# A change to a kernel

A Trainium2 kernel in Tile. Each change is traced through the code before it is run; then its result is given, and at the end why.

## The inputs

From the reference program:

~~~python
D_MODEL = 1024
BATCH = 1
SEQ = 4096
DEPTH = 1
N_META = 16
GRID_W = 64
HEAD_DIM = 64
N_Q_HEADS = 8
N_KV_HEADS = 2
GQA_GROUP = N_Q_HEADS // N_KV_HEADS
ATTN_WIDTH = N_Q_HEADS * HEAD_DIM
KV_WIDTH = N_KV_HEADS * HEAD_DIM
FOURIER_GROUPS = 8
FOURIER_GROUP_DIM = 64
FOURIER_WIDTH = FOURIER_GROUPS * FOURIER_GROUP_DIM
MIX_WIDTH = FOURIER_WIDTH + ATTN_WIDTH
IN_WIDTH = 2 * FOURIER_WIDTH + ATTN_WIDTH + 2 * KV_WIDTH + ATTN_WIDTH
SPLIT_POINTS = (FOURIER_WIDTH, 2 * FOURIER_WIDTH, 2 * FOURIER_WIDTH + ATTN_WIDTH,
                2 * FOURIER_WIDTH + ATTN_WIDTH + KV_WIDTH,
                2 * FOURIER_WIDTH + ATTN_WIDTH + 2 * KV_WIDTH)
Q_BLOCK = 128
ROPE_THETA = 10000.0
AXIS_ROT_DIM = HEAD_DIM // 2
AXIS_N_FREQ = AXIS_ROT_DIM // 2
EPS = 1e-6
kernel_name = "hymba_fnet_axial_gqa_encoder"
_drawn_inputs = setup_inputs
def setup_inputs(seed: int = 0) -> dict:
    key = jax.random.key(seed)
    ks = jax.random.split(key, 10)
    f32 = jnp.float32
    x = jax.random.normal(ks[0], (BATCH, SEQ, D_MODEL), f32)
    meta_tokens = jax.random.normal(ks[1], (N_META, D_MODEL), f32)
    norm_g = 1.0 + 0.05 * jax.random.normal(ks[2], (DEPTH, D_MODEL), f32)
    w_in = jax.random.normal(ks[3], (DEPTH, D_MODEL, IN_WIDTH), f32) * D_MODEL ** -0.5
    w_fmix = jax.random.normal(ks[4], (DEPTH, FOURIER_GROUPS, FOURIER_GROUP_DIM, FOURIER_GROUP_DIM), f32) * FOURIER_GROUP_DIM ** -0.5
    b_fmix = 0.02 * jax.random.normal(ks[5], (DEPTH, FOURIER_GROUPS, FOURIER_GROUP_DIM), f32)
    q_norm_g = 1.0 + 0.05 * jax.random.normal(ks[6], (DEPTH, HEAD_DIM), f32)
    k_norm_g = 1.0 + 0.05 * jax.random.normal(ks[7], (DEPTH, HEAD_DIM), f32)
    w_out = jax.random.normal(ks[8], (DEPTH, MIX_WIDTH, D_MODEL), f32) * MIX_WIDTH ** -0.5
    final_g = 1.0 + 0.05 * jax.random.normal(ks[9], (D_MODEL,), f32)
    return {"x": x, "meta_tokens": meta_tokens, "norm_g": norm_g, "w_in": w_in,
            "w_fmix": w_fmix, "b_fmix": b_fmix, "q_norm_g": q_norm_g, "k_norm_g": k_norm_g,
            "w_out": w_out, "final_g": final_g}
def setup_inputs(seed=0):
    import zlib
    import numpy as np
    out = dict(_drawn_inputs(seed))
    spreads = {}
    factors = {'meta_tokens': 3.13, 'norm_g': 2.687, 'b_fmix': 6.819, 'q_norm_g': 8.0, 'k_norm_g': 8.0}
    for name, (base, spread) in spreads.items():
        noise = np.random.default_rng([zlib.crc32(name.encode()), seed]).standard_normal(out[name].shape)
        drawn = base * np.exp(spread * noise) if base else spread * noise
        out[name] = __import__('jax').numpy.asarray(drawn.astype(out[name].dtype))
    for name, factor in factors.items():
        out[name] = (out[name] * factor).astype(out[name].dtype)
    return out
~~~

## The kernel

This version passes the check below. Parts that the changes do not touch are left out, as marked.

~~~python
from contextlib import ExitStack
import numpy as np
import concourse.bass as bass
import concourse.tile as tile
from concourse import mybir
from concourse.masks import make_identity
F32 = mybir.dt.float32
F16 = mybir.dt.float16
BF16 = mybir.dt.bfloat16
I32 = mybir.dt.int32
AF = mybir.ActivationFunctionType
ALU = mybir.AluOpType
AX = mybir.AxisListType
PSUM = bass.MemoryType.PSUM
DRAM = bass.MemoryType.DRAM
P = 128
D = 1024
ND = 8
# ... lines 19 to 21 left out
NT = 32
HD = 64
NH = 8
NC_, NS_ = 264, 248
# ... lines 26 to 29 left out
WS = 64.0
# ... lines 31 to 35 left out
def emit(tc, a):
    nc = tc.nc
    V, S, T, G = nc.vector, nc.scalar, nc.tensor, nc.gpsimd
    dma = nc.sync.dma_start
    top = ExitStack()
    with top:
        top.enter_context(tc.manual_schedule())
        def pool(st, name, bufs=1, space=None):
            kw = {} if space is None else {"space": space}
            return st.enter_context(tc.tile_pool(name=name, bufs=bufs, **kw))
        dr = pool(top, "dr", 1, DRAM)
        q_d = dr.tile([NT, P, NH, P], F16, name="q_d")
# ... lines 48 to 65 left out
        sh1, sh2 = pool(top, "sh1"), pool(top, "sh2", 2)
# ... lines 67 to 80 left out
        kk = []
        def k_load(runs):
            if not kk:
                kk.append(sh1.tile([P, NT + 1, 2, P], F16, tag="k", name="K0"))
# ... lines 85 to 88 left out
        ld = dict(kk=kk, k_load=k_load, sh1=sh1, sh2=sh2, acs=acs, acs_load=acs_load, cts=cts, ct_load=ct_load)
        phase_a(tc, a, pool, mm3, id16, id32, dict(
            q_d=q_d, k_d=k_d, v_d=v_d, fg_d=fg_d, ag_d=ag_d, r_d=r_d, acs_d=acs_d, ge_d=ge_d, wo_d=wo_d, ld=ld))
        phase_b(tc, a, pool, mm3, id32, id16, dict(
            q_d=q_d, k_d=k_d, v_d=v_d, fg_d=fg_d, ag_d=ag_d, mf_d=mf_d, wo_d=wo_d, ld=ld))
def phase_a(tc, a, pool, mm3, id16, id32, sc):
    nc = tc.nc
    V, S, T, G = nc.vector, nc.scalar, nc.tensor, nc.gpsimd
    dma, adma = nc.sync.dma_start, nc.scalar.dma_start
    q_d, k_d, v_d, fg_d, ag_d, r_d, acs_d, ge_d, wo_d, ld = (
        sc[n] for n in ("q_d", "k_d", "v_d", "fg_d", "ag_d", "r_d", "acs_d", "ge_d", "wo_d", "ld"))
    order = [NT, 0, 31, 15, 16, 14]
# ... lines 101 to 103 left out
        groups.append([t for t in dict.fromkeys(need) if t not in order])
# ... lines 105 to 107 left out
    with ExitStack() as st:
        wp = pool(st, "wa")
        w1 = pool(st, "a1", 1)
        w2 = pool(st, "a2", 2)
        sm = pool(st, "as", 3)
        pp = pool(st, "pp", 4, PSUM)
        pt = pool(st, "pt", 2, PSUM)
        pf = pool(st, "pf", 2, PSUM)
        wh = wp.tile([P, ND, NW], F16, name="wh")
        wl = wp.tile([P, ND, NW], F16, name="wl")
        wcs = ld["sh1"].tile([P, 2, ND, 512], F16, tag="w", name="wcs")
# ... lines 119 to 137 left out
        room = ld["sh1"].tile([P, 4, D], F32, tag="k", name="room")
# ... lines 139 to 163 left out
        def stat_store(ts):
            c0, m = pos[ts[0]], len(ts)
            ps = pt.tile([P, 512], F32, tag="pt", name="pr")
# ... lines 167 to 179 left out
        def weff(c, hf):
            wt = wts[c]
            ps = pf.tile([P, 512], F32, tag="pf", name="pw")
# ... lines 183 to 222 left out
        def xsplit(t):
# ... lines 224 to 226 left out
            S.activation(xh[:, :, :n], xt[:, :, :n], AF.Copy)
            G.tensor_tensor(out=xl[:, :, :n], in0=xt[:, :, :n], in1=xh[:, :, :n], op=ALU.subtract)
            tab = w2.tile([P, 2, 2, HD], F32, tag="tab", name="tab")
            G.tensor_tensor(out=tab[:n], in0=gt[:n], in1=cs[:n].unsqueeze(1).broadcast_to([n, 2, 2, HD]),
                            op=ALU.mult)
            xs[t] = [n, xh, xl, tab]
        def proj(t, c0, c1):
            n, xh, xl, _ = xs[t]
            ps = pp.tile([P, 512], F32, tag="pp", name="ps")
            o = ps[:n, :c1 - c0]
            for d in range(ND):
                T.matmul(o, xh[:, d, :n], wh[:, d, c0:c1], start=d == 0, stop=False)
                T.matmul(o, xh[:, d, :n], wl[:, d, c0:c1], start=False, stop=False)
                if c0:
                    T.matmul(o, xl[:, d, :n], wh[:, d, c0:c1], start=False, stop=d == ND - 1)
            for d in range(ND if c0 else 0, ND):
                T.matmul(o, xl[:, d, :n], wh[:, d, c0:c1], start=False, stop=d == ND - 1)
            return o
        live = {}
        def rot(t, src, lo, hi, w):
            n, m, tab, z = xs[t][0], hi - lo, xs[t][3], live[t]
            lo, hi = lo - z["o"], hi - z["o"]
            V.tensor_tensor(out=z["t1"][:n, lo:hi], in0=src,
                            in1=tab[:n, w, 0].unsqueeze(1).broadcast_to([n, m, HD]), op=ALU.mult)
            V.tensor_tensor(out=z["t2"][:n, lo:hi].rearrange("p h (i two)->p h i two", two=2),
                            in0=src.rearrange("p h (i two)->p h i two", two=2)[:, :, :, ::-1],
                            in1=tab[:n, w, 1].rearrange("p (i two)->p i two", two=2).unsqueeze(1)
                            .broadcast_to([n, m, HD // 2, 2]), op=ALU.mult)
        def tile_kv(t):
# ... lines 256 to 264 left out
            S.activation(z["sq"][:n, 8 - o:10 - o], kp, AF.Square, scale=rt)
            vs = w2.tile([P, 2, HD], F32, tag="vs", name="vs")
            S.activation(vs[:n], kvp[:, P:].rearrange("p (h c)->p h c", c=HD), AF.Copy, scale=rt)
            vst = vsb[pos[t] % 3]
            S.activation(vst[:n, :, 0:64], vs[:n], AF.Copy)
            G.tensor_tensor(out=vst[:n, :, 65:129], in0=vs[:n], in1=vst[:n, :, 0:64], op=ALU.subtract)
            store(v_d[t, :n], vst[:n])
            rot(t, kp, 8, 10, 1)
        def tile_q(t):
            n = xs[t][0]
            qp = proj(t, 256, 768).rearrange("p (h c)->p h c", c=HD)
            S.activation(live[t]["sq"][:n, 0:8], qp, AF.Square, scale=rw[:n, pos[t]:pos[t] + 1])
            rot(t, qp, 0, 8, 0)
        def tile_norm(t):
            n, z = xs[t][0], live[t]
            h0 = 0 if t < NT else 8
            ssq = sm.tile([P, 10], F32, tag="ssq", name="ssq")
            rq = sm.tile([P, 10], F32, tag="rq", name="rq")
            t1, t2 = z["t1"][:n], z["t2"][:n]
            G.tensor_tensor(out=t1, in0=t1, in1=t2, op=ALU.add)
            V.tensor_reduce(ssq[:n, h0:], z["sq"][:n], axis=AX.X, op=ALU.add)
            V.tensor_scalar(out=ssq[:n, h0:], in0=ssq[:n, h0:], scalar1=1.0 / HD, scalar2=EPS,
                            op0=ALU.mult, op1=ALU.add)
# ... lines 288 to 290 left out
            G.tensor_tensor(out=t1, in0=t1, in1=rq[:n, h0:].unsqueeze(2).broadcast_to([n, 10 - h0, HD]),
                            op=ALU.mult)
        def tile_gate(t, c0, dst):
            ps = proj(t, c0, c0 + 512)
            go = w2.tile([P, 512], F32, tag=f"g{c0}", name=f"g{c0}")
            S.activation(go, ps, AF.Silu, scale=rw[:, pos[t]:pos[t] + 1])
            adma(dst[t * P:(t + 1) * P], go)
        def tile_stack(t):
            n, qn, ks = xs[t][0], live[t]["t1"], ksb[pos[t] % 2]
            kn = qn[:n, 8 - live[t]["o"]:]
            if t < NT:
                qs = live[t]["qs"] = w2.tile([P, NH, 2, HD], F16, tag="qs", name="qs")
                S.activation(qs[:, :, 0], qn[:, 0:8], AF.Copy)
                V.tensor_tensor(out=qs[:, :, 1], in0=qn[:, 0:8], in1=qs[:, :, 0], op=ALU.subtract)
            S.activation(ks[:n, :, 0, 0], kn, AF.Copy)
            S.activation(ks[:n, :, 0, 1], kn, AF.Copy)
            V.tensor_tensor(out=ks[:n, :, 1, 0], in0=kn, in1=ks[:n, :, 0, 0], op=ALU.subtract)
        def tile_tr(t):
            n, ks = xs.pop(t)[0], ksb[pos[t] % 2]
            z = live.pop(t)
            kt = pt.tile([P, 8, P], F16, tag="pt", name="kt")
            for i in range(4):
                T.transpose(kt[:, i, :n], ks[:n, i // 2, i % 2].rearrange("p a b->p (a b)"), id16[:n, :n])
# ... lines 314 to 316 left out
            if t < NT:
                qt = pt.tile([P, 8, P], F16, tag="pt", name="qt")
                for h in range(NH):
                    T.transpose(qt[:, (h % 2) * 4 + h // 2], z["qs"][:, h].rearrange("p a b->p (a b)"), id16)
                qo = w2.tile([P, NH, P], F16, tag="qo", name="qo")
                S.activation(qo, qt, AF.Copy)
                adma(q_d[t], qo)
        fst = {}
        def first(i):
            return i * P + (0 if i < 4 else 5) if i < 8 else 4 * P
        def fold_load(i, k):
            n = P if i < 8 else NTAIL
            if k == 0:
                fst["rb", i] = w1.tile([P, 4, P], F32, tag="rb", name="rb")
            if k == 0 or i == 0:
                b = first(i)
                for s, o in enumerate((b, L - b - n + 1, HALF + b, HALF - b - n + 1)):
                    if i or s // 2 == k:
                        dma(fst["rb", i][:, s, :n], r_d[0:1, o:o + n].broadcast_to([P, n]))
            sg = ld["sh2"].tile([P, 2, ND, P], F32, tag="c", name="sg")
            dma(sg[:, :, :, :n], a["fx"][i, k] if i < 8 else a["ft"][k])
            fst["sg", i, k] = sg
        def fold_scale(i, k, e):
            n = P if i < 8 else NTAIL
            sg = fst["sg", i, k]
            rr = fst["rb", i][:, 2 * k + e, :n]
            if e == (0 if 4 <= i < 8 else 1):
                rr = rr[:, ::-1]
            G.tensor_tensor(out=sg[:, e, :, :n], in0=sg[:, e, :, :n],
                            in1=rr.unsqueeze(1).broadcast_to([P, ND, n]), op=ALU.mult)
        def fold_add(i, k):
            n = P if i < 8 else NTAIL
            sg = fst["sg", i, k]
            p = w1.tile([P, ND, P], F32, tag="pq", name="pq")
            V.tensor_tensor(out=p[:, :, :n], in0=sg[:, 0, :, :n], in1=sg[:, 1, :, :n], op=ALU.add)
            V.tensor_tensor(out=sg[:, 0, :, :n], in0=sg[:, 0, :, :n], in1=sg[:, 1, :, :n], op=ALU.subtract)
            fst["pd", i, k] = (p, sg[:, 0])
        def fold_hi(i, k, x):
            h = w2.tile([P, ND, P], F16, tag=f"fh{x}", name=f"fh{x}")
            fst["h", i, k, x] = h
            S.activation(h, fst["pd", i, k][x], AF.Copy)
        def fold_lo(i, k, x):
            l = w2.tile([P, ND, P], F16, tag=f"fl{x}", name=f"fl{x}")
            fst["l", i, k, x] = l
            (V if x else G).tensor_tensor(out=l, in0=fst["pd", i, k][x], in1=fst["h", i, k, x], op=ALU.subtract)
        def even_load(i):
            fst["ge", i] = w1.tile([P, 512], F32, tag="ge", name="ge")
            dma(fst["ge", i], ge_d[7 - i])
        def fproj(i, k, x):
            w, nn = (wsn, NS_) if x else (wc, NC_)
            h, l = fst.pop(("h", i, k, x)), fst.pop(("l", i, k, x))
            m = P if i < 8 else 32 + NTAIL
            ps = pf.tile([P, 512], F32, tag="pf", name="pf")
            o = ps[:m, :nn]
            for d in range(ND):
                mm3(o, h[:, d, :m], l[:, d, :m], w[0][:, d], w[1][:, d], d == 0, d == ND - 1)
            cs = slice(NC_, 512) if x else slice(0, NC_)
            if i == 8:
                for odd in range(2):
                    o = ps[32 * odd:32 * odd + NTAIL, :nn]
                    tl = w1.tile([P, NC_], F16, tag="tl", name="tl")[:, :nn]
                    th = w1.tile([P, NC_], F16, tag="th", name="th")[:, :nn]
                    lt = w1.tile([P, NC_], F16, tag="lt", name="lt")[:, :nn]
                    V.memset(tl, 0.0)
                    S.activation(th[0:NTAIL], o, AF.Copy, scale=1.0 / WS)
                    V.scalar_tensor_tensor(out=lt[0:NTAIL], in0=o, scalar=1.0 / WS, in1=th[0:NTAIL],
                                           op0=ALU.mult, op1=ALU.subtract)
                    V.tensor_copy(tl[0:NTAIL], th[0:NTAIL])
                    V.tensor_copy(tl[32:32 + NTAIL], lt[0:NTAIL])
                    V.tensor_copy(tl[64:64 + NTAIL], th[0:NTAIL])
                    dma(acs_d[odd, :, 8, 0, cs], tl)
            elif k == 0:
                f = w1.tile([P, NC_], F32, tag=f"f0{x}", name=f"f0{x}")[:, :nn]
                S.activation(f, o, AF.Copy, scale=1.0 / WS)
                fst["f", i, x] = f
            else:
                f = fst.pop(("f", i, x))
                def put(g, ty, j):
                    hl = w2.tile([P, 2, NC_], F16, tag="ahl", name="ahl")[:, :, :nn]
                    S.activation(hl[:, 0], g, AF.Copy)
                    G.tensor_tensor(out=hl[:, 1], in0=g, in1=hl[:, 0], op=ALU.subtract)
                    dma(acs_d[ty, :, j, :, cs], hl)
                g = w1.tile([P, NC_], F32, tag="fe1", name="fe1")[:, :nn]
                V.scalar_tensor_tensor(out=g, in0=o, scalar=-1.0 / WS, in1=f, op0=ALU.mult, op1=ALU.add)
                put(g, 1, i)
                g = w1.tile([P, NC_], F32, tag="fe0", name="fe0")[:, :nn]
                V.scalar_tensor_tensor(out=g, in0=o, scalar=1.0 / WS, in1=f, op0=ALU.mult, op1=ALU.add)
                if i < 4:
                    dma(ge_d[i, :, cs], g)
                else:
                    ge = fst["ge", i][:, cs]
                    h = w1.tile([P, NC_], F32, tag="fe1", name="fe1")[:, :nn]
                    V.tensor_tensor(out=h, in0=ge, in1=g, op=ALU.add)
                    put(h, 0, 7 - i + 4 * x)
                    V.tensor_tensor(out=g, in0=ge, in1=g, op=ALU.subtract)
                    put(g, 0, 7 - i + 4 * (1 - x))
        def tail():
            pd = []
            for k in range(2):
                fold_scale(8, k, 0)
# ... lines 417 to 423 stand in the diff
            for x in range(2):
                f = w1.tile([P, ND, P], F32, tag="pq", name="pq")
                V.memset(f, 0.0)
                for c0, op in ((64, ALU.add), (32, ALU.subtract)):
                    V.tensor_tensor(out=f[:, :, c0:c0 + NTAIL], in0=pd[0][:, x, :, :NTAIL],
                                    in1=pd[1][:, x, :, :NTAIL], op=op)
                mir = f[:, :, 67:69][:, :, ::-1]
                V.tensor_tensor(out=f[:, :, 0:2], in0=f[:, :, 64:66], in1=mir, op=ALU.add)
                V.tensor_copy(f[:, :, 2:3], f[:, :, 66:67])
                V.tensor_tensor(out=f[:, :, 3:5], in0=f[:, :, 64:66], in1=mir, op=ALU.subtract)
                fst["pd", 8, 0] = (f, f)
# ... lines 435 to 437 left out
        def fix_load():
            fix["wst"] = w1.tile([P, ND, P], F32, tag="pq", name="wst").rearrange("p (e g) c -> p e g c", e=2)
            fix["sgn"] = wp.tile([P, 2], F32, name="sgn")
            dma(fix["wst"], a["wst"])
            dma(fix["sgn"], a["sgn"])
        def fix_prep():
            wst, sgn = fix["wst"], fix["sgn"]
            wv = w2.tile([P, ND, P], F32, tag="xt", name="wv").rearrange("p (e g) c -> p e g c", e=2)
            wvh, wvl = (ld["sh1"].tile([P, 2, 4, P], F16, tag=t, name=n) for t, n in (("mh", "wvh"), ("ml", "wvl")))
            V.scalar_tensor_tensor(out=wv[:, 0], in0=wst[:, 0], scalar=sgn[:, 0:1], in1=wst[:, 1],
                                   op0=ALU.mult, op1=ALU.add)
            V.scalar_tensor_tensor(out=wv[:, 1], in0=wst[:, 1], scalar=sgn[:, 0:1], in1=wst[:, 0],
                                   op0=ALU.mult, op1=ALU.add)
            S.activation(wvh, wv, AF.Copy, scale=WS)
            V.scalar_tensor_tensor(out=wvl, in0=wv, scalar=WS, in1=wvh, op0=ALU.mult, op1=ALU.subtract)
            ld["wv"] = (wvh, wvl)
        def wo_load(d):
            dma(room[:, d % 2], a["wo"][d * P:(d + 1) * P])
        def wo_split(d):
            wt, hl = room[:, d % 2], room[:, 2 + d % 2].bitcast(F16).rearrange("p (w c) -> p w c", w=2)
            S.activation(hl[:, 0], wt, AF.Copy, scale=WS)
            V.scalar_tensor_tensor(out=hl[:, 1], in0=wt, scalar=WS, in1=hl[:, 0], op0=ALU.mult, op1=ALU.subtract)
# ... lines 460 to 463 left out
        def at(slot, f, *args):
            plan.setdefault(slot, []).append((f, args))
        for c, hf in [(c, hf) for c in range(4) for hf in range(2)]:
            at(c * 2 + hf, weff, c, hf)
        for i in range(8):
            b = i * PER + 2
            if i < 7:
                ts = groups[i + 1]
                ss = sm.tile([P, len(ts)], F32, tag=f"ss{len(ts)}", name="ss", bufs=1)
                for c, t in enumerate(ts):
                    d = 2 * c if i == 0 else c
# ... lines 475 to 481 stand in the diff
                at(b + 8, even_load, i)
            for k in range(2):
                o = b + 6 * k
                at(o, fold_scale, i, k, 0)
                at(o + 1, fold_scale, i, k, 1)
                at(o + 2, fold_add, i, k)
                at(o + 3, fold_hi, i, k, 0)
                at(o + 4, fold_lo, i, k, 0)
                at(o + 4, fold_hi, i, k, 1)
                at(o + 5, fold_lo, i, k, 1)
                at(o + 9, fproj, i, k, 0)
                at(o + 12, fproj, i, k, 1)
        for d in range(10):
            if d > 1:
                at(7 * PER + 2 + d, wo_split, d - 2)
            if d < 8:
                at(7 * PER + 2 + d, wo_load, d)
        b = 8 * PER + 3
        at(b, tail)
        at(b + 3, fproj, 8, 0, 0)
        at(b + 4, fproj, 8, 0, 1)
        at(b + 5, ld["ct_load"], 0)
        at(b + 5, ld["ct_load"], 1)
        at(b + 8, ld["acs_load"], 0)
        at(b + 9, fix_load)
        at(b + 14, fix_prep)
        done = 27
        def runs(ts):
            out = [(t, t + 1) for t in ts if t == NT]
            for t in sorted(ts):
                if t < NT:
                    if out and out[-1][1] == t:
                        out[-1] = (out[-1][0], t + 1)
                    else:
# ... lines 516 to 522 stand in the diff
        dma(g64, a["g"])
        V.tensor_scalar(out=g64, in0=g64, scalar1=WS, scalar2=None, op0=ALU.mult)
        for t in vsb:
            G.memset(t, 1.0)
        for t in ksb:
            G.memset(t, 0.0)
            G.memset(t[:, :, 1, 1, 0:8], 256.0)
        ss0 = wp.tile([P, 6], F32, name="ss0")
        G.memset(ss0, float(D))
        KV, QC, GA, GB = (0, 256), (256, 768), (768, 1280), (1280, 1792)
        warm = sm.tile([P, 6], F32, tag="warm", name="warm")
        S.activation(warm, ss0, AF.Copy)
# ... lines 535 to 555 left out
        stat_end(order[:3], ss0[:, 0:3])
# ... lines 557 to 593 left out
        stat_store(order[:3])
# ... lines 595 to 598 left out
        for d_, s_ in late:
            dma(d_, s_)
        late[:] = [None]
        dma(dch, a["dch"])
        for c, t in enumerate((15, 16, 14)):
            stat(t, ss0, 3 + c)
            weff_load(c)
        stat_end(order[3:6], ss0[:, 3:6])
# ... lines 607 to 610 left out
        plan[0][:0] = [(stat_store, (order[3:6],)), (fold_load, (0, 1))]
        slot = 0
        for j in range(3, NT + 1):
            t = order[j]
            if j + 2 <= NT:
                xload(order[j + 2])
            if j < NT:
                xsplit(order[j + 1])
# ... lines 619 to 624 left out
            tile_tr(order[j - 1])
# ... lines 626 to 630 left out
        tile_tr(order[-1])
        for s in sorted(plan):
            deal(s)
def phase_b(tc, a, pool, mm3, id32, id16, sc):
    nc = tc.nc
    V, S, T, G = nc.vector, nc.scalar, nc.tensor, nc.gpsimd
    dma = nc.sync.dma_start
    q_d, k_d, v_d, fg_d, ag_d, mf_d, wo_d, ld = (
        sc[n] for n in ("q_d", "k_d", "v_d", "fg_d", "ag_d", "mf_d", "wo_d", "ld"))
    LAG = 5
    with ExitStack() as st:
        bp = pool(st, "bp")
        w1 = pool(st, "b1", 1)
        w2 = pool(st, "b2", 2)
        wk = pool(st, "bw", LAG + 3)
        sm = pool(st, "bs", 2)
        pm = pool(st, "pm", 2, PSUM)
# ... lines 648 to 650 left out
        K = [ld["kk"][0], bp.tile([P, NT + 1, 2, P], F16, name="K1")]
# ... lines 652 to 656 left out
        G.memset(K[1][:, NT, :, NMETA:], 0.0)
        G.memset(VV[:, NT], 0.0)
        for t in qB:
            G.memset(t[64:P], 0.0)
        for t in nm:
            G.memset(t, 0.0)
        pairs = [(b, p) for b in range(NQB) for p in range(4)]
        def qload(b, part=(0, 1)):
            src = q_d[4 * b:4 * b + 4].rearrange("t p h c->p t h c")
# ... lines 666 to 671 left out
        def k1_load():
            dma(K[1][:, NT, :, :NMETA], k_d[NT, :, 2:4, :NMETA])
            for i in range(2):
                s = slice(16 * i, 16 * i + 16)
                dma(K[1][:, s], k_d[s, :, 2:4].rearrange("t p a c->p t a c"))
        def v_load(i):
            if i == 3:
                dma(VV[:NMETA, NT], v_d[NT, :NMETA])
            s = slice(8 * i, 8 * i + 8)
# ... lines 681 to 687 left out
        wvh, wvl = ld["wv"]
        bias, stk8 = (w2.tile([P, 512], F32, tag="mf", name=n) for n in ("bias", "stk8"))
        stk = w1.tile([P, 4, P], F32, tag="hh", name="stk")
        thl = w1.tile([P, 2, 2, 4, P], F16, tag="yo", name="thl")
        mos = w2.tile([P, 4, 512], F32, tag="ob", name="mo")
        fgs = {}
        stk8 = stk8.rearrange("p (g c)->p g c", c=P)
        def fix_load():
            dma(bias, a["bias"])
            V.memset(stk8[0:64], 0.0)
# ... lines 698 to 702 left out
        def dft_units(i, spare):
            u, odd = seq[i], int(i > 8)
            if i == 0 or unit[i] != unit[i - 1]:
                fcur["ct"] = ld["cts"].pop(0)
            ct, src = fcur["ct"], ld["acs"][odd]
            mms = []
            ps = []
# ... lines 710 to 713 left out
            def one(x, slot, chunk, w, first, last):
                if not ps:
                    ps.append((pv if spare else pp).tile([P, 512], F32, tag="o" if spare else "po", name="pd"))
                cs = slice(0, NC_) if x == 0 else slice(NC_, 512)
                r = ps[0][:, cs]
                if chunk == 8:
                    T.matmul(r, ct[0:96, x, slot], src[0:96, 8, 0, cs], start=False, stop=last,
                             skip_group_check=True)
                else:
                    T.matmul(r, ct[:, x, slot + (w == 2)], src[:, chunk, int(w == 1), cs],
                             start=first, stop=False, skip_group_check=True)
            for x in range(2):
                row = []
                for s0, c0, n, st in parts:
                    row += [(x, s0 + 2 * c, c0 + c, w) for c in range(n) for w in range(3)] + [(x, st, 8, 0)]
                mms += [z + (k == 0, k == len(row) - 1) for k, z in enumerate(row)]
            def gather():
                rows = slice(32 * odd, 32 * odd + 4) if u is LAST else slice(0, P)
                sk = stk8 if u is LAST else stk
                c = ps[0][:4 if u is LAST else P]
                S.activation(sk[rows, :, 0:64], c[:, 0:256].rearrange("p (g c)->p g c", g=4), AF.Copy, scale=FNORM)
                hi = sk[rows, :, 64:].rearrange("p g (e c)->p g e c", e=2)
                S.activation(hi[:, :, :, 0], c[:, 256:264].rearrange("p (g e)->p g e", e=2), AF.Copy, scale=FNORM)
# ... lines 737 to 749 stand in the diff
                ps = pq.tile([P, 512], F32, tag="s", name="s").rearrange("p (g c)->p g c", c=P)
            else:
                ps = pm.tile([P, 2, 512], F32, tag="m", name="m")[:, 0].rearrange("p (g c)->p g c", c=P)
            for g in range(4):
                T.transpose(ps[:, g, :n], sk[:n, g], id32[:n, :n])
# ... lines 755 to 767 stand in the diff
                if ver == 0:
                    skip = max(0, (NMETA - k0 + st - 1) // st)
                    return [(skip, P - skip, k0 + st * skip - NMETA, st)]
                return [(0, P, L - k0 - st * (P - 1) - NMETA, st)]
            if ver == 0:
                return [(0, 4, 2 * 1025 - NMETA, 2), (32, 4, 2 * 1024 + 1 - NMETA, 2)]
            return [(61, 3, L - 2 * 1027 - NMETA, 2), (28, 4, L - 2055 - NMETA, 2)]
        def rows(d, t0, n, st):
            return d[t0:t0 + st * (n - 1) + 1:st]
        def fg_load(u):
# ... lines 778 to 780 left out
            elif seq[u][0] < NMETA:
                V.memset(fgu[0:32, 0], 0.0)
            for ver in range(2):
                for p0, n, t0, st in runs_of(u, ver):
                    dma(fgu[p0:p0 + n, ver], rows(fg_d, t0, n, st))
        def mix(u, early):
            n = 64 if seq[u] is LAST else P
            mo = mos[:, 2 * (u % 2):2 * (u % 2) + 2]
            if early:
                t = [pq.tile([P, 512], F32, tag="s", name="s") for _ in range(2)]
            else:
                t = pm.tile([P, 2, 512], F32, tag="m", name="m")
                t = [t[:, i] for i in range(2)]
            for ver in range(2):
                for g in range(4):
# ... lines 796 to 809 stand in the diff
                    held.append((rows(mf_d, t0, m, st), mo[p0:p0 + m, ver]))
        flist = []
        SPARE = 8
        fcur = {}
        def f_fill():
            done = []
            for i, u in enumerate(seq):
                flist.append(("begin", i))
                flist.extend([("d", None)] * (50 if i > 8 else 52 if u is LAST else 26))
# ... lines 819 to 825 stand in the diff
                flist.insert(min(pos_ + (8 if i < 8 else 13), end), ("t", (trans, i)))
        f_fill()
        def f_step(n, heavy, early=False):
            while flist:
                k, arg = flist[0]
                if k == "begin":
                    mms, gather = dft_units(arg, arg % 2 == 0 and arg < SPARE)
                    fcur.update(mms=mms, gather=gather, i=arg)
                    if arg != 8:
                        fg_load(arg)
                elif k == "d":
                    if n == 0:
                        return
                    n -= 1
                    fcur["mms"].pop(0)()
                elif k == "gap":
                    flist.pop(0)
                    return
                elif k == "gather":
                    fcur["gather"]()
                    if arg + 1 < len(seq) and unit[arg] != unit[arg + 1] and unit[arg] + 2 < 14:
                        ld["ct_load"](unit[arg] + 2)
                    release()
                    if arg == 8:
                        ld["acs_load"](1)
                    flist.pop(0)
                    if not early:
                        return
                    continue
                else:
                    if not heavy:
                        return
                    heavy -= 1
                    f, u = arg
                    f(u, early)
                flist.pop(0)
        woh, wol = [], []
        def wo_load():
            woh.append(ld["sh1"].tile([P, ND, D], F16, tag="w", name="woh"))
            wol.extend(ld["sh2"].tile([P, 4, D], F16, tag="c", name="wol") for _ in range(2))
            for d in range(0, ND, 2):
                dma(woh[0][:, d:d + 2], wo_d[0, :, d:d + 2])
                dma(wol[d // 4][:, d % 4:d % 4 + 2], wo_d[1, :, d:d + 2])
        met, rowt = {}, []
# ... lines 870 to 876 stand in the diff
                    rs = slice(64 * e, 64 * e + 64)
                    T.matmul(t[:, e], q[rs, s, p], K[kv][rs, 4 * c:4 * c + 4, 0], start=True, stop=True)
                V.tensor_reduce(mx[:, s, :, c], t, axis=AX.X, op=ALU.max)
            def meta():
                ps = range(4) if b else range(p, p + 2)
                if p == 0:
                    met[b] = sm.tile([P, 2, 4, 4], F32, tag="met", name="met")
                t = pm.tile([P, 2, 512], F32, tag="m", name="m")
                for x in ps:
                    for e in range(2):
                        rs = slice(64 * e, 64 * e + 64)
                        for s in range(4):
                            o = 64 * x + 16 * s
                            T.matmul(t[:, e, o:o + 16], q[rs, s, x], K[x // 2][rs, NT, 0, :NMETA],
                                     start=x == ps[0] and s == 0, stop=True, skip_group_check=x > ps[0] or s > 0)
# ... lines 892 to 898 stand in the diff
                V.scalar_tensor_tensor(out=n[:, 64:72].rearrange("p (e s)->p e s", s=4),
                                       in0=m.rearrange("p s e->p e s"), scalar=-1.0 / 256.0,
                                       in1=met[b][:, :, p], op0=ALU.mult, op1=ALU.min)
            def fin():
                t = pm.tile([P, 2, 512], F32, tag="m", name="m")
                T.matmul(t[:, 0, :P], n, id16, start=True, stop=True)
                rowt.append(t)
            def put():
                t = rowt.pop()
                V.tensor_tensor(
                    out=qB[b % 2].rearrange("p s (e q) c->p e s q c", e=2)[64:72, :, :, p],
# ... lines 910 to 916 stand in the diff
        def stream(i):
            b, p = pairs[i]
            kv = p // 2
            if p == 0:
                obs[b] = w2.tile([P, 4, 512], F32, tag="ob", name="ob")
            ob = obs[b]
            out = []
            for e in range(2):
                h = 2 * p + e
                qa, qb = qA[b % 2][:, :, 4 * e + p], qB[b % 2][:, :, 4 * e + p]
                acc = []
                for t in range(NT + 1):
                    out.append(step(h, kv, t, qa, qb, acc, ob, gts[i][:, :, e * HD:(e + 1) * HD]))
            return out
        def step(h, kv, t, qa, qb, acc, ob, gate):
            d = {}
            def qk(eng):
                s = pq.tile([P, 512], F32, tag="s", name="s")
                T.matmul(s, K[kv][:, t, 0], qa, start=True, stop=False)
                T.matmul(s, K[kv][:, t, 1], qb, start=False, stop=True)
                pe = wk.tile([P, 512], F32, tag="pe", name="pe")
                rr = wk.tile([P, 512], F16, tag="rr", name="rr")
                S.activation(pe, s, AF.Exp, scale=HD ** -0.5)
                hi = pe.bitcast(BF16)[:, 1::2]
                eng.tensor_tensor(out=rr, in0=pe, in1=hi, op=ALU.subtract)
                d["hi"], d["rr"] = hi, rr
            def pvm():
                if t == 0:
                    acc.append(pv.tile([P, 512], F32, tag="o", name="o"))
# ... lines 946 to 948 left out
                for s in range(4):
                    cs = slice(s * P, (s + 1) * P)
                    c0 = s * 129
                    if s < 3:
                        T.matmul(o[:, c0:c0 + 129], hi[:, cs], va, start=t == 0 and s == 0, stop=t == NT,
                                 skip_group_check=True)
                    else:
                        T.matmul(o[:, c0:c0 + 65], hi[:, cs], vh, start=False, stop=t == NT,
                                 skip_group_check=True)
                        T.matmul(o[:, c0:c0 + 64], hi[:, cs], vl, start=False, stop=t == NT,
                                 skip_group_check=True)
                    T.matmul(o[:, c0:c0 + 65], rr[:, cs], vh, start=False, stop=t == NT, skip_group_check=True)
                if t == NT:
                    tt = w2.tile([P, 452], F32, tag="tt", name="tt")
                    rc = sm.tile([P, 4], F32, tag="rc", name="rc")
                    S.activation(tt, o[:, :452], AF.Copy)
# ... lines 965 to 967 left out
                    G.tensor_tensor(out=dst[:, 0:3], in0=tv[:, :, 0:64], in1=tv[:, :, 65:129], op=ALU.add)
                    G.tensor_tensor(out=dst[:, 0:3], in0=dst[:, 0:3], in1=gate[:, 0:3], op=ALU.mult)
                    G.tensor_tensor(out=dst[:, 3], in0=tt[:, 387:451], in1=gate[:, 3], op=ALU.mult)
                    G.tensor_tensor(out=dst, in0=dst, in1=rc.unsqueeze(2).broadcast_to([P, 4, HD]), op=ALU.mult)
# ... lines 972 to 983 left out
        def out_tr(b, s):
            mf, xr = pst[b, s]
            t = pm.tile([P, 2, 512], F32, tag="m", name="m")
            tv = t.rearrange("p a (b c)->p (a b) c", c=P)
            for j in range(8):
                src = mf[:, j * P:(j + 1) * P] if j < 4 else obs[b][:, s, (j - 4) * P:(j - 3) * P]
                T.transpose(tv[:, j], src, id32)
            mh = ld["sh1"].tile([P, 8, P], F16, tag="mh", name="mh")
            ml = ld["sh1"].tile([P, 8, P], F16, tag="ml", name="ml")
            S.activation(mh, tv, AF.Copy)
            pst[b, s] = [mh, ml, xr]
            return lambda: V.tensor_tensor(out=ml, in0=tv, in1=mh, op=ALU.subtract)
        def out_units(b, s):
            d = {}
            def one(k, j):
# ... lines 999 to 1001 left out
                cs = slice(k * 512, (k + 1) * 512)
                i, w = j // 3, j % 3
                T.matmul(d["po"], (ml if w == 2 else mh)[:, i],
                         wol[i // 4][:, i % 4, cs] if w == 1 else woh[0][:, i, cs], start=j == 0, stop=j == 23)
                if j == 23:
                    if k == 0:
                        d["hh"] = w1.tile([P, D], F32, tag="hh", name="hh")
                    V.scalar_tensor_tensor(out=d["hh"][:, cs], in0=d["po"], scalar=1.0 / WS, in1=xr[:, cs],
                                           op0=ALU.mult, op1=ALU.add)
            return [[(lambda k=k, j=j: one(k, j)) for j in range(24)] for k in range(2)], d
        def out_end(b, s, d):
            xr, hh = pst.pop((b, s))[-1], d["hh"]
            ss = sm.tile([P, 1], F32, tag="ss", name="ss")
            rf = sm.tile([P, 1], F32, tag="rf", name="rf")
            def square():
                S.activation(xr, hh, AF.Square, accum_out=ss)
            t = sm.tile([P, 1], F32, tag="r1t", name="r1t")
            h = sm.tile([P, 1], F32, tag="r1h", name="r1h")
            def guess():
                V.tensor_scalar(out=ss, in0=ss, scalar1=1.0 / D, scalar2=EPS, op0=ALU.mult, op1=ALU.add)
# ... lines 1022 to 1024 left out
            def scale():
                yo = w1.tile([P, D], F32, tag="yo", name="yo")
# ... lines 1027 to 1029 left out
            return square, guess, newton, newton, newton, scale
        def root0(y, x, t, h):
            V.tensor_scalar(out=t.bitcast(I32), in0=x.bitcast(I32), scalar1=1, scalar2=None,
                            op0=ALU.logical_shift_right)
            V.tensor_scalar(out=y.bitcast(I32), in0=t.bitcast(I32), scalar1=-1, scalar2=0x5F3759DF,
                            op0=ALU.mult, op1=ALU.add)
            V.tensor_scalar(out=h, in0=x, scalar1=-0.5, scalar2=None, op0=ALU.mult)
        def root1(y, t, h):
            V.tensor_scalar(out=t, in0=y, scalar1=y, scalar2=h, op0=ALU.mult, op1=ALU.mult)
            V.tensor_scalar(out=y, in0=t, scalar1=1.5, scalar2=y, op0=ALU.add, op1=ALU.mult)
        AT = [0, 5, 9, 15, 19, 23, 26, 30, 34, 38, 42, 45, 49, 52, 55, 58]
        MT, TR, O0, O1 = 60, 12, 15, 39
# ... lines 1042 to 1071 stand in the diff
        assert fcur["i"] >= SPARE
        def block0(g, mid):
            if g < 3:
# ... lines 1075 to 1083 stand in the diff
                dma(fgb[0], a["fgb"])
                wo_load()
                release()
        pend = []
        prev = None
        for i, (b, p) in enumerate(pairs):
            if p == 1 and b + 1 < NQB:
                qload(b + 1)
            if i > 4:
                out_load(b - 1, p)
            elif i == 4:
                load_mf(0, 0)
            gs, last = [], {}
            if i + 1 < len(pairs):
                gs, meta, red, fin, put = max_units(i + 1)
# ... lines 1099 to 1105 left out
            for j, (qk, pvm) in enumerate(stream(i)):
                qk(V if j in on_dve else G)
# ... lines 1108 to 1115 left out
                for f in gs[:n]:
                    f()
                gs = gs[n:]
# ... lines 1119 to 1136 left out
                pend.append(pvm)
                if len(pend) > LAG:
                    pend.pop(0)()
        b = NQB - 1
        hv, lv = (t[(b + 1) % 2].rearrange("p a h c->p (a h) c") for t in (qA, qB))
        def tail_tr(s, part):
            src = pst[b, s][0] if part == 0 else obs[b][:, s]
            t = pq.tile([P, 512], F32, tag="s", name="s")
            for j in range(4):
                T.transpose(t[:, j * P:(j + 1) * P], src[:, j * P:(j + 1) * P], id32)
            x = slice(4 * (2 * s + part), 4 * (2 * s + part) + 4)
            tv = t.rearrange("p (j c)->p j c", c=P)
            S.activation(hv[:, x], tv, AF.Copy)
            V.tensor_tensor(out=lv[:, x], in0=tv, in1=hv[:, x], op=ALU.subtract)
        accs = {}
        def tail_mm(s, part):
            if part == 0:
                accs[s] = pm.tile([P, 2, 512], F32, tag="m", name="m")
            for k in range(2):
                cs = slice(k * 512, (k + 1) * 512)
                for i in range(4 * part, 4 * part + 4):
                    for w in range(3):
                        T.matmul(accs[s][:, k], (lv if w == 2 else hv)[:, 8 * s + i],
                                 wol[i // 4][:, i % 4, cs] if w == 1 else woh[0][:, i, cs],
                                 start=i == 0 and w == 0, stop=i == 7 and w == 2, skip_group_check=True)
        def tail_end(s):
            acc, xr = accs.pop(s), pst.pop((b, s))[1]
            yo = w1.tile([P, D], F32, tag="yo" if s % 2 else "hh", name="yo")
            ss = sm.tile([P, 2], F32, tag="ss2", name="ss2")
            rf = sm.tile([P, 1], F32, tag="rf", name="rf")
            for k in range(2):
                cs = slice(k * 512, (k + 1) * 512)
                V.scalar_tensor_tensor(out=xr[:, cs], in0=acc[:, k], scalar=1.0 / WS, in1=xr[:, cs],
                                       op0=ALU.mult, op1=ALU.add)
                S.activation(yo[:, cs], xr[:, cs], AF.Square, accum_out=ss[:, k:k + 1])
                G.tensor_tensor(out=xr[:, cs], in0=xr[:, cs], in1=fgb[0][:, cs], op=ALU.mult)
            V.tensor_scalar(out=ss[:, 0:1], in0=ss[:, 0:1], scalar1=ss[:, 1:2], scalar2=1.0 / D,
                            op0=ALU.add, op1=ALU.mult)
            V.tensor_scalar(out=ss[:, 0:1], in0=ss[:, 0:1], scalar1=EPS, scalar2=None, op0=ALU.add)
            t = sm.tile([P, 1], F32, tag="r1t", name="r1t")
            h = sm.tile([P, 1], F32, tag="r1h", name="r1h")
# ... lines 1178 to 1180 left out
            S.activation(yo[:, 0:512], xr[:, 0:512], AF.Copy, scale=rf)
# ... lines 1182 to 1187 left out
        while pend:
            pend.pop(0)()
# ... lines 1190 to 1218 left out
def shape_constants():
# ... lines 1220 to 1227 left out
    for g in range(2):
        r = slice(g * HD, g * HD + HD)
# ... lines 1230 to 1242 left out
    order = fold_order()
    q = np.arange(4 * P + 2)
    for x, (fn, key) in enumerate(((np.cos, "ce"), (np.sin, "se"))):
        for ty in range(2):
            ks = 4 * q + (2 if ty else 4)
            mh, ml = split(fn(2 * np.pi * (np.outer(n, ks) % L) / L) * wgt[key][:, None])
            t = slice(0, 3) if x == ty else slice(3, 5)
            rows = 4 * P + np.arange(3 if x == ty else 2)
            for v in range(5):
                cols = slice(v * P, v * P + P) if v < 4 else slice(4 * P, 4 * P + 2)
                to = slice(0, P) if v < 4 else slice(1 - ty, 4, 2)
# ... lines 1254 to 1259 left out
    for x, (fn, key) in enumerate(((np.cos, "co"), (np.sin, "so"))):
        mh, ml = split((fn(2 * np.pi * (np.outer(n, ks) % L) / L) * wgt[key][:, None])[order])
        for v in range(9):
            cols = slice(v * P, v * P + P) if v < 8 else slice(NM, QUART)
            to = slice(0, cols.stop - cols.start)
# ... lines 1265 to 1336 left out
~~~

## The check

Each version is built for the chip and then run in the instruction-level simulator with its race detector on. The run must end, and the outputs must be finite and agree with the reference within bounds. A version can fail by a data race, a semaphore race, a deadlock, NaN or inf, wrong values, a read of memory that it has not written, or a refusal by the build. The simulator fills memory that was never written with NaN and refuses most reads of bytes that still belong to an earlier tile. Tile gives a tile its slot at its first write; tiles of one tag take their slots in the order in which the code first writes them, while other ready work may be reordered; a deadlock over slots is found when the kernel is built.

## Change 1, to the kernel above

~~~diff
--- before.py
+++ after.py
@@ -417,7 +417,7 @@
                 fold_scale(8, k, 1)
                 fold_add(8, k)
                 p, d = fst["pd", 8, k]
-                c = w1.tile([P, 2, ND, 8], F32, tag=f"tc{k}", name=f"tc{k}")
+                c = w1.tile([P, 2, ND, 8], F32, tag=("tl", "th")[k], name=f"tc{k}")
                 V.tensor_copy(c[:, 0, :, :NTAIL], p[:, :, :NTAIL])
                 V.tensor_copy(c[:, 1, :, :NTAIL], d[:, :, :NTAIL])
                 pd.append(c)
@@ -475,7 +475,7 @@
                     at(b + d, stat_load, t)
                     at(b + d + 2, stat, t, ss, c)
                 at(b + (8 if i == 0 else len(ts) + 1), stat_end, ts, ss)
-                at(b + (10 if i == 0 else len(ts) + 3), stat_store, ts)
+                at(b + (10 if i == 0 else 9 if len(ts) > 4 else len(ts) + 3), stat_store, ts)
             at(b + 11, fold_load, i + 1, 0)
             at(b + (17 if i < 7 else 12), fold_load, i + 1, 1)
             if i > 3:
@@ -516,7 +516,24 @@
                         out.append((t, t + 1))
             return out
         at(done * 4 + 2 - 3 * 4, ld["k_load"], runs(order[:done]))
-        ld["rest"] = runs(order[done:])
+        at((NT - 3) * 4 + 2, ld["k_load"], runs(order[done:-2]))
+        ld["rest"] = runs(order[-2:])
+        mx0 = ld["mx0"] = ld["sh1"].tile([P, 4, 2, 8], F32, tag="mx0", name="mx0")
+        def q0_load():
+            fst["q0"] = w1.tile([P, 4, P], F16, tag="rb", name="q0")
+            for e in range(2):
+                dma(fst["q0"][64 * e:64 * e + 64], q_d[0:4].rearrange("t p h c->p t h c")[0:64, :, 4 * e])
+        def max0(s, c):
+            for e in range(2):
+                rs = slice(64 * e, 64 * e + 64)
+                ps = pf.tile([P, 512], F32, tag="pf", name="pm")
+                fst["pm", e] = ps
+                T.matmul(ps, fst["q0"][rs, s], ld["kk"][0][rs, 4 * c:4 * c + 4, 0], start=True, stop=True)
+            for e in range(2):
+                V.tensor_reduce(mx0[:, s, e, c:c + 1], fst["pm", e], axis=AX.X, op=ALU.max)
+        at(b + 6, q0_load)
+        for k, (c, s_) in enumerate((c, s_) for c in (0, 3, 4, 7) for s_ in range(4)):
+            at(b + 7 + min(k, 13), max0, s_, c)
         def deal(slot):
             for f, args in plan.pop(slot, ()):
                 f(*args)
@@ -737,13 +754,10 @@
                 S.activation(hi[:, :, :, 1:], c[:, NC_:].rearrange("p (g e c)->p g e c", g=4, e=2), AF.Copy,
                              scale=FNORM)
             return [(lambda z=z: one(*z)) for z in mms], gather
-        behind, held = [], []
+        held = []
         def release():
             while held:
                 dma(*held.pop(0))
-        def catch_up():
-            while behind:
-                behind.pop(0)()
         def trans(u, early):
             n, sk = (64, stk8) if seq[u] is LAST else (P, stk)
             if early:
@@ -755,13 +769,8 @@
             th, tl, thr, tlr = (thl[:, i, k, :, :n] for i in range(2) for k in range(2))
             S.activation(th, ps[:, :, :n], AF.Copy)
             S.activation(thr, th[:, :, ::-1], AF.Copy)
-            def rest():
-                V.tensor_tensor(out=tl, in0=ps[:, :, :n], in1=th, op=ALU.subtract)
-                G.tensor_copy(tlr, tl[:, :, ::-1])
-            if early:
-                behind.append(rest)
-            else:
-                rest()
+            V.tensor_tensor(out=tl, in0=ps[:, :, :n], in1=th, op=ALU.subtract)
+            G.tensor_copy(tlr, tl[:, :, ::-1])
         def runs_of(i, ver):
             if seq[i] is not LAST:
                 k0, st, _ = seq[i]
@@ -796,14 +805,8 @@
                     mm3(t[ver][:n, g * P:(g + 1) * P], thl[:, ver, 0, g, :n], thl[:, ver, 1, g, :n],
                         wvh[:, ver, g], wvl[:, ver, g], True, True)
             for ver in range(2):
-                if early:
-                    S.activation(mo[:n, ver], t[ver][:n], AF.Copy, scale=1.0 / WS)
-                else:
-                    V.scalar_tensor_tensor(out=mo[:n, ver], in0=t[ver][:n], scalar=1.0 / WS, in1=bias[:n],
-                                           op0=ALU.mult, op1=ALU.add)
-            if early:
-                G.tensor_tensor(out=mo[:n], in0=mo[:n], in1=bias[:n].unsqueeze(1).broadcast_to([n, 2, 512]),
-                                op=ALU.add)
+                V.scalar_tensor_tensor(out=mo[:n, ver], in0=t[ver][:n], scalar=1.0 / WS, in1=bias[:n],
+                                       op0=ALU.mult, op1=ALU.add)
             G.tensor_tensor(out=mo[:n], in0=mo[:n], in1=fgs.pop(u)[:n], op=ALU.mult)
             for ver in range(2):
                 for p0, m, t0, st in runs_of(u, ver):
@@ -819,7 +822,7 @@
                 flist.append(("gather", i))
                 if i != 8:
                     done.append((len(flist), i))
-                flist.extend([("gap", None)] * (12 if i == 8 else int(8 < i < 17)))
+                flist.extend([("gap", None)] * (16 if i == 8 else int(8 < i < 17)))
             for pos_, i in reversed(done):
                 end = len(flist)
                 flist.insert(min(pos_ + (21 if i < 8 else 34), end), ("t", (mix, i)))
@@ -870,7 +873,7 @@
         def max_units(i):
             b, p = pairs[i]
             kv, q, n = p // 2, qP[b % 2], nm[i % 2]
-            mx = sm.tile([P, 4, 2, 8], F32, tag="mx", name="mx")
+            mx = ld["sh1"].tile([P, 4, 2, 8], F32, tag="mx0", name="mx") if i else ld["mx0"]
             def grp(s, c):
                 t = pm.tile([P, 2, 512], F32, tag="m", name="m")
                 for e in range(2):
@@ -892,7 +895,7 @@
                 mb = met[b][:, :, ps[0]:ps[-1] + 1]
                 V.tensor_reduce(mb, t[:, :, 64 * ps[0]:64 * ps[-1] + 64].rearrange("p e (x s k)->p e x s k", s=4, k=16),
                                 axis=AX.X, op=ALU.max)
-                V.tensor_scalar(out=mb, in0=mb, scalar1=-1.0 / 256.0, scalar2=None, op0=ALU.mult)
+                S.activation(mb, mb, AF.Copy, scale=-1.0 / 256.0)
             def red():
                 m = sm.tile([P, 4, 2], F32, tag="mm", name="mm")
                 V.tensor_reduce(m, mx, axis=AX.X, op=ALU.max)
@@ -910,7 +913,7 @@
                     in0=t[64:72, 0, :P].unsqueeze(1).unsqueeze(1).broadcast_to([8, 2, 4, P]),
                     in1=id32[64:72, 64:72].rearrange("p (e s)->p e s", s=4).unsqueeze(3).broadcast_to([8, 2, 4, P]),
                     op=ALU.mult)
-            order = [(s, c) for c in (0, 3, 4, 7, 1, 2, 5, 6) for s in range(4)]
+            order = [(s, c) for c in ((0, 3, 4, 7, 1, 2, 5, 6) if i else (2, 6, 1, 5)) for s in range(4)]
             first = p == 0 or (b == 0 and p == 2)
             return [(lambda s=s, c=c: grp(s, c)) for s, c in order], [meta] if first else [], red, fin, put
         obs = {}
@@ -1042,30 +1045,27 @@
         NORM = [9, 13, 17, 21, 28, 32]
         fgb = []
         qload(0, (0,))
+        ld["k_load"](ld["rest"])
         f_step(50, 0)
         gs, meta, red, fin, put = max_units(0)
         gs += meta
         n = 0
-        INIT = 11
+        INIT = 20
         while gs:
-            gs.pop(0)()
-            catch_up()
-            if gs:
-                gs.pop(0)()
-            f_step(INIT, 1, True)
+            for f in gs[:2]:
+                f()
+            gs = gs[2:]
+            f_step(INIT, 2, True)
             n += 1
             if n == 1:
                 fix_load()
-                ld["k_load"](ld["rest"])
-            elif n == 4:
+            elif n == 2:
                 qload(0, (1,))
-            elif n == 13:
+            elif n == 7:
                 v_load(0)
                 gload(0)
-        catch_up()
         red()
         f_step(22, 1, True)
-        catch_up()
         fin()
         f_step(12, 0, True)
         put()
@@ -1075,9 +1075,8 @@
                 v_load(g + 1)
             if g == 8:
                 k1_load()
-            catch_up()
             if 6 <= g < 4 * 66:
-                f_step(3 if g % 2 else 2, 1 if mid else 0)
+                f_step(3 if g % 3 else 2, 1 if mid else 0)
             if not flist and not fgb:
                 assert g < 4 * 66 - 6
                 fgb.append(w2.tile([P, D], F32, tag="fgb", name="fgb"))
~~~

### Trace

1. The diff, hunk by hunk.
 - `tail`: the staging tiles `tc0`/`tc1` take tags `tl` and `th` of pool `w1`.
 - `stat_store`: its slot becomes `b + 9` for groups longer than four.
 - Phase A: a second `k_load` of `order[done:-2]` at slot `(NT-3)*4+2`, a new `mx0` tile in `sh1`, `q0_load` (tag `rb`) and sixteen `max0` calls on PSUM tag `pf`.
 - `trans`, `mix`: the early variants, `behind` and `catch_up` go.
 - `f_fill`: 16 gaps after unit 8.
 - `max_units`: `mx` moves to `sh1` tag `mx0`; `meta` scales on `S`; pair 0 runs only c = 2, 6, 1, 5.
 - Start of phase B: `k_load(rest)` moves up, `INIT` becomes 20, heavy becomes 2, and the `n` thresholds change.
 - `block0`: `f_step` count 3 on `g % 3`.

2. Tags `tl`/`th`. The new tenant is `[P, 2, ND, 8]` F32, 512 bytes; the old one is `[P, NC_]` F16, 528 bytes. `tail` writes `c` for k = 0 and k = 1, and reads both through `pd` in the same call. `fproj(8, ...)` writes `tl` and `th` at b+3 and later. The lifetimes do not cross, so one slot each suffices.

3. Store of statistics. Rebuilding the groups from `first(i)`, L = 4112 and HALF = 2056 gives sizes 6, 4, 4, 4, 5, 4, 4, 2, which total 33 tiles. The five-tile group has `stat_end` at b+6, the store now at b+9, and `fold_load` reading `r_d` at b+11. The write still precedes the read.

4. Early K and `max0`. The assignment of `PER` is left out; the printed spacing (`o = b + 6 * k`, and `fold_load` of block i+1 at b+11 before its scale at b+PER) fits 12. That gives b = 99, `q0_load` at 105 and `max0` at 106 to 119. Does `max0` read K tiles that no one has loaded? c = 0, 3, 4, 7 needs tiles 0-3, 12-15, 16-19 and 28-31. By the groups above, `order[27:31]` is {6, 8, 22, 24} and `order[-2:]` is {7, 23}. All tiles needed sit in `order[:27]`, loaded at slot 98.

5. `q0`. Head 2p+e lies at index 4e+p, because `tile_tr` writes column `(h % 2) * 4 + h // 2`; for p = 0 that is `4 * e`, as loaded. Each half is `[64, 4, 128]`, matching its source. Tag `rb` was last read by `fold_scale(8, ...)` in `tail` at 99, before 105. The two matmuls of a `max0` call use row groups 0-63 and 64-127 but separate `pf` tiles, hence separate banks. The Trainium skill's PSUM page warns about different row tiles in one bank; here each slot's reuse waits on the `V.tensor_reduce` that reads it.

6. `mx0`. `max0` fills c = 0, 3, 4, 7 and `grp` fills 2, 6, 1, 5, so `red` reads eight written columns per (s, e). For later pairs one slot serves: the first `V.tensor_reduce` into the new `mx` follows the previous `red` on `V`. Both `q0` and `mx0` are finite and legal operands: `V` may read PSUM and F16 feeds the matmul.

7. `meta` scaling on `S`: `mb` is SBUF, in place, Copy with an immediate scale. This is legal, and the readers of `met` come later in the code.

8. Removal of `behind`. `rest()` formerly read `ps` and wrote `tl` at a later point. It now sits right after `th`, and `mix` reads `thl` afterwards. No wait is lost through that. `mix` now uses `bias` in `V.scalar_tensor_tensor` as `in1`; before, the early path used it in `G.tensor_tensor`. Both forms read `bias`, so who writes it before the first read must be checked.

9. The writer of `bias`. The tile is made by `bias, stk8 = (w2.tile(...) ...)`, which writes nothing. The printed write is `dma(bias, a["bias"])` in phase B's `fix_load`. The printed call is in the init loop: `f_step(INIT, 2, True)`, then `n += 1`, then `if n == 1: fix_load()`. So the first `f_step` of the loop is traced before the write. Does that step reach a `mix`?

10. The list around unit 1. `f_fill` appends begin 0 (index 0), 26 d (1-26) and gather 0 (27), so `done` holds position 28 for i = 0. Index 28 is begin 1 and 29 to 54 are its d entries. Insertions run in reverse, so those for later units land at higher indices. `mix` 0 goes in at 28+21 = 49, after 20 d entries (29-48). `trans` 0 then goes in at 36, after 7 d entries. The order is begin 1, 7 d, `trans` 0, 13 d, `mix` 0, 6 d, gather 1.

11. The preceding `f_step(50, 0)`, with early False: begin 0, 26 d, gather 0, pop, and `if not early: return`. The list head is then begin 1.

12. First trip of the loop, `f_step(20, 2, True)`:
 - begin 1 builds `dft_units(1)` and loads `fg` for 1;
 - 7 d leave n = 13;
 - `trans` 0 leaves heavy = 1;
 - 13 d leave n = 0.
 
 The head is now ("t", (mix, 0)). The test `if n == 0: return` stands only in the "d" branch. The last branch returns only on `not heavy`, and heavy is 1. So `f(u, early)` runs `mix(0, True)`, and only the following d returns.

13. The former values show the difference. With `INIT = 11` and heavy 1, the first trip ran 7 d, `trans` 0 and 4 d, so `fix_load` came before any `mix`. The new budget of 20 lands exactly on `mix` 0, and the second heavy unit lets it run.

14. Consequence. `mix(0)` runs `V.scalar_tensor_tensor(out=mo[:n, ver], in0=t[ver][:n], scalar=1.0 / WS, in1=bias[:n], ...)` while `bias` has no earlier write. Tile orders instructions by traced accesses; a DMA traced after the read is ordered after it and cannot feed it. The read meets bytes never written under that tile. Lines 698 to 702, which follow the printed lines of `fix_load`, are left out; the one visible call is the late one.

15. The rest of the loop. Nine trips (16 `grp` and one `meta`, two per trip) leave the list 24 d into unit 7. `f_step(22, 1, True)` passes gather 7 and begins unit 8, so `assert fcur["i"] >= SPARE` holds with 8. The `k_load(rest)` for tiles 7 and 23 stands ahead of every `grp`, so no unloaded K is read there.

16. Weighing. Early K, `mx0` and the tag reuse hold up. The read of `bias` ahead of its DMA is fixed by the code's order on every schedule, at the first trip of the init loop. The forecast is a read of never-written memory; a refusal by the builder for the same read, or NaN as a later symptom, is less likely to be the first report.

Verdict before the run: it reads memory that it has not written, or goes out of bounds (chance of passing: 5 in 100).

### Result

The version read memory that it had not written, or went out of bounds.

~~~text
RuntimeError: Attempt to read data for sbuf tensor bias_7967 (id: 856) accessed memory that's potentially conflicting with
  - wv_7566 (line 445, 
~~~

## Trying a fix

Step 14 found this fault: bias_7967 is the tile whose DMA follows its reader, mix(0). The conflicting wv_7566, line 445, is phase A's tile from fix_prep; the message is cut after it. The write must precede the loop's first f_step, leaving the new budget intact.

~~~diff
--- before.py
+++ after.py
@@ -1052,4 +1052,5 @@
         n = 0
         INIT = 20
+        fix_load()
         while gs:
             for f in gs[:2]:
@@ -1058,7 +1059,5 @@
             f_step(INIT, 2, True)
             n += 1
-            if n == 1:
-                fix_load()
-            elif n == 2:
+            if n == 2:
                 qload(0, (1,))
             elif n == 7:
~~~

With fix_load() ahead of the loop, the bias DMA is traced before mix(0), which is then ordered behind it. No tile or byte is added, and wv's last use lies in phase A, so the DMA has nothing later to wait for. The memset of stk8 moves with it and still precedes the gather of LAST. What remains is a second fault behind the stopped read, such as one in the early max0 work; this looks less likely. Chance of passing: 82 in 100.

The patched version passed the check.

The pass confirms that `fix_load()` ahead of the first trip gives `mix` 0 its bias, though the patched version was not run on a chip. It cures the fault and keeps `INIT` at 20 and both heavy units. The DMA and the `stk8` memset now stand ahead of the first two groups. By the printed lines, a call just before `f_step(50, 0)` would serve too. The pass proves no other hunk alone.

## Why change 1 failed

The rule is the code's order: in straight code like this, of the writes to a tile Tile by itself makes a read wait only for those traced before it, so here the write traced later supplies nothing. Before the change, 11 small units and one heavy unit ended the first trip 4 d after `trans` 0, and only that budget protected the late `fix_load()`. A chip would be harmed too: the first `mix` has no write to wait for and would add leftover bytes as bias (not run).

The trace in hindsight. The forecast was right, by the right cause. Steps 9 to 12 decided it. Recounted, 28+21 = 49, 28+8 = 36 and the nine trips with 24 d in unit 7 hold; so do the group sizes totalling 33.

Step 16's "never-written memory" is loose: the refusal was over bytes that an earlier tile had used, as step 14's "never written under that tile" allows.

The groups and `PER` in steps 3 and 4 were rebuilt past left-out lines. The refusal settles that no left-out line writes `bias` in time. The patched version's pass shows no fault in the early K, the `mx0` work or the `tl`/`th` reuse in the simulator, without testing any of them alone.

To carry over. When a change enlarges the work budget of a step that drains a queue, count which queued entries the first call now reaches, including heavy units run after the small-unit count hits zero, and check that each tile they read is written, in the code's order, before the entry that reads it, be it ahead of that call or within it.
